# A change to a kernel

A Trainium2 kernel in Tile for eight cores. Each change is traced through the code before it is run; then its result is given, and at the end why.

## The inputs

From the reference program:

~~~python
D_MODEL = 1024
BATCH = 1
SEQ = 256
DEPTH = 2
HEAD_DIM = 64
ROPE_THETA = 10000.0
Q_BLOCK = 128
NORM_EPS = 1e-6
NEG_INF = -1e30
NSA_HEADS = 8
NSA_GROUPS = 2
NSA_HPG = NSA_HEADS // NSA_GROUPS
CMP_LEN = 32
CMP_STRIDE = 16
CMP_HIDDEN = 256
SEL_LEN = 64
SEL_TOPN = 16
WINDOW = 512
FORCE_SCORE = 1e4
RET_HEADS = 4
RET_QK_DIM = 64
RET_V_DIM = 128
RET_CHUNK = 128
FOX_HEADS = 8
D_FF = 2816
N_EXPERTS = 8
TOP_K = 2
D_FF_EXPERT = 3584
N_DENSE = (DEPTH + 1) // 2
N_MOE = DEPTH // 2
NSA_Q = NSA_HEADS * HEAD_DIM
NSA_KV = NSA_GROUPS * HEAD_DIM
RET_QK = RET_HEADS * RET_QK_DIM
RET_V = RET_HEADS * RET_V_DIM
FOX_W = FOX_HEADS * HEAD_DIM
IN_SPLITS = (NSA_Q, NSA_KV, NSA_KV, NSA_KV, NSA_KV, NSA_KV, NSA_KV, 3 * NSA_HEADS,
             RET_QK, RET_QK, RET_V, RET_V,
             FOX_W, FOX_W, FOX_W, FOX_HEADS,
             3 * D_MODEL)
D_IN = sum(IN_SPLITS)
kernel_name = 'hybrid_nsa_retention_fox_moe_block'
_drawn_inputs = setup_float32
def setup_float32(seed: int = 0) -> dict:
    key = jax.random.key(0)
    keys = iter(jax.random.split(key, 32))
    def nrm(shape, scale):
        return jax.random.normal(next(keys), shape, jnp.float32) * scale
    D = D_MODEL
    L_dh = CMP_LEN * HEAD_DIM
    return {
        'x': nrm((BATCH, SEQ, D), 1.0),
        'c': nrm((BATCH, D), 1.0),
        'ada_w': nrm((DEPTH, D, 6 * D), 0.5 * D ** -0.5),
        'ada_b': nrm((DEPTH, 6 * D), 0.02),
        'norm_mix': 1.0 + nrm((DEPTH, D), 0.02),
        'norm_ffn': 1.0 + nrm((DEPTH, D), 0.02),
        'w_in': nrm((DEPTH, D, D_IN), D ** -0.5),
        'cmp_k_pe': nrm((DEPTH, CMP_LEN, HEAD_DIM), 0.1),
        'cmp_k_w1': nrm((DEPTH, L_dh, CMP_HIDDEN), L_dh ** -0.5),
        'cmp_k_w2': nrm((DEPTH, CMP_HIDDEN, HEAD_DIM), CMP_HIDDEN ** -0.5),
        'cmp_v_pe': nrm((DEPTH, CMP_LEN, HEAD_DIM), 0.1),
        'cmp_v_w1': nrm((DEPTH, L_dh, CMP_HIDDEN), L_dh ** -0.5),
        'cmp_v_w2': nrm((DEPTH, CMP_HIDDEN, HEAD_DIM), CMP_HIDDEN ** -0.5),
        'fox_f_bias': 3.0 + nrm((DEPTH, FOX_HEADS), 0.5),
        'w_read_nsa': nrm((DEPTH, NSA_Q, D), NSA_Q ** -0.5),
        'w_read_ret': nrm((DEPTH, RET_V, D), RET_V ** -0.5),
        'w_read_fox': nrm((DEPTH, FOX_W, D), FOX_W ** -0.5),
        'w_out': nrm((DEPTH, D, D), D ** -0.5),
        'ffn_w1': nrm((N_DENSE, D, D_FF), D ** -0.5),
        'ffn_w3': nrm((N_DENSE, D, D_FF), D ** -0.5),
        'ffn_w2': nrm((N_DENSE, D_FF, D), D_FF ** -0.5),
        'router_w': nrm((N_MOE, D, N_EXPERTS), D ** -0.5),
        'moe_w1': nrm((N_MOE, N_EXPERTS, D, D_FF_EXPERT), D ** -0.5),
        'moe_w3': nrm((N_MOE, N_EXPERTS, D, D_FF_EXPERT), D ** -0.5),
        'moe_w2': nrm((N_MOE, N_EXPERTS, D_FF_EXPERT, D), D_FF_EXPERT ** -0.5),
        'final_norm': 1.0 + nrm((D,), 0.02),
    }
def setup_float32(seed=0):
    import zlib
    import numpy as np
    out = dict(_drawn_inputs(seed))
    spreads = {}
    factors = {'norm_mix': 4.91,
     'norm_ffn': 3.58,
     'cmp_k_pe': 8.0,
     'cmp_k_w2': 2.843,
     'cmp_v_pe': 6.912,
     'final_norm': 2.804}
    for name, (base, spread) in spreads.items():
        noise = np.random.default_rng([zlib.crc32(name.encode()), seed]).standard_normal(out[name].shape)
        drawn = base * np.exp(spread * noise) if base else spread * noise
        out[name] = __import__('jax').numpy.asarray(drawn.astype(out[name].dtype))
    for name, factor in factors.items():
        out[name] = (out[name] * factor).astype(out[name].dtype)
    return out
def setup_inputs():
    return {k: jnp.asarray(v).astype(jnp.bfloat16) for k, v in setup_float32(0).items()}
~~~

## The kernel

This version passes the check below. Parts that the changes do not touch are left out, as marked.

~~~python
import math
import numpy as np
import ml_dtypes
import concourse.bass as bass
from concourse import mybir
BF = mybir.dt.bfloat16
F32 = mybir.dt.float32
H = mybir.dt.float16
U16 = mybir.dt.uint16
ALU = mybir.AluOpType
ACTF = mybir.ActivationFunctionType
AX = mybir.AxisListType
AXES = ("core_a", "core_b", "hbm")
GROUPS = [list(range(8))]
EPS = 1e-6
NEG = -1e30
TMW = 352
CAP = 64
NCH = 14
PW = 262
def input_shard_spec():
    return {
# ... lines 23 to 40 left out
def _tables():
# ... lines 42 to 62 left out
    ang = np.arange(256, dtype=np.float64)[None, :] * np.tile(inv, 4)[:, None]
# ... lines 64 to 84 left out
def kernel(tc, ins, outs):
    nc = tc.nc
    pe, dve, act, pool, sp = nc.tensor, nc.vector, nc.scalar, nc.gpsimd, nc.sync
    T = {k: nc.inline_tensor(v, name="tab_" + k) for k, v in _tables().items()}
    pid = nc.partition_id()
    ORDERED = {pe.engine, dve.engine, act.engine}
    SYNC = mybir.DependencyInfo(mybir.DependencyClass.Sync, mybir.DependencyReason.DATA)
# ... lines 92 to 97 left out
    ):
# ... lines 99 to 101 left out
        def load(out, in_, split=1):
            n = out.shape[1]
            for q in range(split):
                z = slice(q * n // split, (q + 1) * n // split)
                i = sp.dma_start(out=out if split == 1 else out[:, z], in_=in_ if split == 1 else in_[:, z])
                if len(_chain) >= _depth[0]:
                    tc.add_manual_dep(i.ins, _chain[-_depth[0]].ins.name, SYNC, reason="pace")
                _chain.append(i)
        CB = 12288
        OFF = {"ada": 0, "f13": CB, "f2": 23552}
        o_ = 29696
        for nm, n in (("TM", TMW), ("KV", 128), ("A", 128), ("B", 128), ("C", 128), ("E", 64)):
            OFF[nm], o_ = o_, o_ + 16 * n
        for nm, n in (("k1", 8192), ("v1", 8192), ("k2", 256), ("v2", 256), ("RG", 2048), ("MG", 6144), ("rd", 2048), ("rr", 1024), ("wo", 2048)):
            OFF[nm], o_ = o_, o_ + n
        RING = (o_ + 31) // 32 * 32
        assert RING >= 6 * CB
        def wt(nm, shape, l):
            return rp.tile(shape, BF, name=f"{nm}_{l}", offset=OFF[nm])
        def PS(dt=F32):
            _cnt[0] += 1
            w = 512 if dt == F32 else 1024
            return pp.tile([128, w], dt, name=f"ps{_cnt[0]}", tag="ps")
        def mm(out, lhsT, rhs, start, stop):
            return pe.matmul(out, lhsT=lhsT, rhs=rhs, start=start, stop=stop)
        def warm(n):
            p = PS()
            for _ in range(n):
                mm(p[:, 0:256], identb, identb_t[:, 2:4, :], True, True)
        def tt_(name="t"):
            return tp.tile([128, 257], F32, name=name, tag="t", bufs=4)
        def rab(name="rab"):
            return tp.tile([128, 256], F32, name=name, tag="rab", bufs=4)
        rows = cp.tile([128, 128], BF, name="rows")
        nc.gpsimd.memset(rows[:], 0.0)
        ada = [None, None]
        def load_ada(l):
            w = wt("ada", [128, 8, 768], l)
            for h in range(2):
                load(
                    w[:, :, h * 384 : (h + 1) * 384],
                    ins["ada_w"][l, :, h * 384 : (h + 1) * 384].rearrange("(k p) f -> p k f", p=128),
                    2,
                )
            ada[l] = w
        sp.dma_start(out=rows[0:8, :], in_=ins["c"][0, :].rearrange("(k p) -> k p", p=128))
        identb_t = cp.tile([128, 4, 128], BF, name="cbt")
        sp.dma_start(out=identb_t[:], in_=T["cb"][:, :, :])
        load_ada(0)
        identb, cmask, _, onesb = (identb_t[:, k, :] for k in range(4))
# ... lines 152 to 160 left out
        xs = cp.tile([128, 2, 128], BF, name="xs")
        act.dma_start(out=xs[:], in_=ins["x"][0].rearrange("(j p) d -> p j d", p=128))
        identf = cp.tile([128, 128], F32, name="identf")
        act.dma_start(out=identf[:], in_=T["identf"][:, :])
        identh_t = cp.tile([128, 128], H, name="identh")
        act.dma_start(out=identh_t[:], in_=T["ch"][:, :])
        identh = identh_t[:]
        Rmf = cp.tile([128, 128], F32, name="Rmf")
        cs = cp.tile([128, 4, 256], F32, name="cs")
        U = cp.tile([128, 256], H, name="U")
        iota1 = cp.tile([128, 256], H, name="iota1")
        cmt = cp.tile([128, 2, 16], F32, name="cm")
        dec = cp.tile([128, 256], F32, name="dec")
        fb = cp.tile([128, 2], BF, name="fb")
        rw = cp.tile([128, 8, 8], BF, name="rw")
        def load_tables():
            load(cs[:], T["cs"][:, :, :])
            load(Rmf[:], T["Rm"][:, :])
            load(U[:], T["U"][:, :])
            load(fb[:], ins["fox_f_bias"][:, :].rearrange("l o -> o l").to_broadcast([128, 2]))
        def load_tables2():
            load(cmt[:], T["cm"][:, :, :])
            load(dec[:], T["dec"][bass.ds(pid * 128, 128), :])
        nhalf = cp.tile([128, 2], F32, name="nhalf")
# ... lines 185 to 187 left out
        colsb = cp.tile([128, 128], BF, name="colsb")
        dve.tensor_copy(colsb[:], rt[:, 0:128])
        cols = cp.tile([128, 32], F32, name="cols")
# ... lines 191 to 194 left out
        xT = ap.tile([128, 256], F32, name="xT", tag="xT", bufs=2)
        dve.tensor_copy(xT[:], xp[:, 0:256])
        th = tp.tile([128, 8], F32, name="thc")
        act.activation(th[:], cols[:, 0:8], ACTF.Tanh, scale=0.5)
        sc2 = tp.tile([128, 8], F32, name="sc2")
        dve.scalar_tensor_tensor(sc2[:], in0=th[:], scalar=1.0, in1=cols[:, 0:8], op0=ALU.add, op1=ALU.mult)
        scb = cp.tile([128, 8], H, name="scb")
        dve.tensor_scalar(scb[:], in0=sc2[:], scalar1=0.5, scalar2=None, op0=ALU.mult)
        _ag = [0]
        def allgather(mine, w, pool_=None, tag=None, bufs=1):
            _ag[0] += 1
            ev = (pool_ or ap).tile([128, 8, w], H, name=f"ev{_ag[0]}", tag=tag or f"ev{_ag[0]}", bufs=bufs)
            with tc.collective(replica_groups=GROUPS, shared_outs=[ev[:]], sems=1) as cc:
                (recv,) = cc.sems
                inc = cc.remote_dma_broadcast_einops(
                    ev[:].bitcast(U16), mine.bitcast(U16), remote_sem=recv, repeat="R p f -> S p R f"
                )
                cc.wait_inc(recv, inc, acquire=[ev[:]])
            return ev
        mods, shs = [None, None], [None, None]
        def mod_mm(l, mine):
            w = ada[l]
            p = PS()
            for j in range(6):
                for k in range(8):
                    mm(p[:, j : j + 1], w[:, k, j * 128 : (j + 1) * 128], scb[:, k : k + 1], k == 0, k == 7)
            dve.tensor_tensor(mine.bitcast(F32), in0=p[:, 0:6], in1=cols[:, 8 + 6 * l : 14 + 6 * l], op=ALU.add)
        def mod_fin(l, ev):
            g = cp.tile([128, 48], F32, name="modg")
            dve.tensor_copy(g[:].rearrange("p (r c) -> p r c", c=6), ev.bitcast(F32))
            m = cp.tile([128, 8], F32, name=f"mod{l}")
# ... lines 226 to 230 left out
            sh = cp.tile([128, 2, 8], H, name=f"sh{l}")
            dve.tensor_copy(sh[:, 0, :], g[:, 0:8])
            dve.tensor_tensor(sh[:, 1, :], in0=g[:, 0:8], in1=sh[:, 0, :], op=ALU.subtract)
            sh2 = cp.tile([128, 8], F32, name=f"shf{l}")
            dve.tensor_copy(sh2[:], g[:, 24:32])
            mods[l], shs[l] = m, (sh, sh2)
        modp = cp.tile([128, 12], H, name="modp")
        mod_mm(0, modp[:])
        mod_fin(0, allgather(modp[:], 12, cp)[:])
        def send_x(x, gsc, sh, low=False):
            w = PW + 258 if low else PW
            pay = ap.tile([128, w], H, name=f"pay{_ag[0]}", tag="pay")
            sq = tp.tile([128, 256], BF, name="sq")
# ... lines 244 to 260 left out
        def get_rstd(ev):
            ss = tp.tile([128, 2], F32, name="ss")
            dve.tensor_reduce(
                ss[:], in_=ev[:, :, 258:262].bitcast(F32).rearrange("p r j -> p j r"), axis=AX.X, op=ALU.add
            )
            v = tp.tile([128, 2], F32, name="var")
            dve.tensor_scalar(v[:], in0=ss[:], scalar1=1.0 / 1024, scalar2=EPS, op0=ALU.mult, op1=ALU.add)
            r = tp.tile([128, 2], F32, name="rstd", bufs=2)
            pool.tensor_tensor(r[:], in0=v[:], in1=nhalf[:], op=ALU.pow)
            return r
        def rstd_row(r):
            p = PS()
            for j in range(2):
                mm(p[:, j * 128 : (j + 1) * 128], r[:, j : j + 1].to_broadcast([128, 128]), identf[:], True, True)
            rx = tp.tile([128, 257], F32, name="rx")
            pool.memset(rx[:, 256:257], 1.0)
            act.copy(rx[:, 0:256], p[:, 0:256])
            return rx
        W = {}
        def load_in(l):
# ... lines 281 to 283 left out
            def new(nm, n):
                W[nm] = wt(nm, [128, 8, n], l)
                return W[nm]
            def ld(w, c, s, n):
                load(w[:, :, c : c + n], src[l, :, s].rearrange("(k p) f -> p k f", p=128), 1 if n < 128 else 2)
            w = new("KV", 128)
# ... lines 290 to 339 left out
        def mixing(l, ev, x, m):
            w = dict(W)
            sh = shs[l][0]
            TM = w["TM"]
            def wcol(nm, c=0):
                return lambda k: w[nm][:, k, c : c + 128]
            def proj(lhs, low=False, lo=0):
                p = PS()
                for k in range(8):
                    mm(p[lo:128, 0:257], lhs(k), ev[:, k, 0:257], k == 0, k == 7 and not low)
                if low:
                    for k in range(8):
                        mm(p[lo:128, 0:257], lhs(k), ev[:, k, PW : PW + 257], False, k == 7)
                return p
            def evac(p, rx, lo=0):
                t = tt_()
                dve.tensor_tensor(t[lo:128], in0=p[lo:128, 0:257], in1=rx[lo:128], op=ALU.mult)
                return t
            half = bass.ds((pid % 2) * 128, 128)
            def tmbias():
                bp = PS()
                for k in range(8):
                    mm(bp[:, 0:TMW], sh[:, 0, k : k + 1].to_broadcast([128, 128]), TM[:, k, :], k == 0, False)
                    mm(bp[:, 320:TMW], sh[:, 1, k : k + 1].to_broadcast([128, 128]), TM[:, k, 320:TMW], False, k == 7)
                b = tp.tile([128, TMW], F32, name="btm")
                act.copy(b[:], bp[:, 0:TMW])
                return b
            r = get_rstd(ev)
            vt = ap.tile([128, 2, 320], H, name=f"vt{l}", tag="vt")
            zg = tp.tile([128, 2, 32], F32, name="zg")
            def tmproj(j):
                p = PS()
                for k in range(8):
                    mm(p[:, 0:TMW], ev[:, k, j * 128 : (j + 1) * 128], TM[:, k, :], k == 0, False)
                    mm(p[:, 320:TMW], ev[:, k, PW + j * 128 : PW + (j + 1) * 128], TM[:, k, 320:TMW], False, k == 7)
                return p
            def zgate(j, p):
                dve.scalar_tensor_tensor(
                    zg[:, j, :], in0=p[:, 320:352], scalar=r[:, j : j + 1], in1=bias_tm[:, 320:352], op0=ALU.mult, op1=ALU.add
                )
            def vtok(j, p):
                dve.scalar_tensor_tensor(
                    vt[:, j, :], in0=p[:, 0:320], scalar=r[:, j : j + 1], in1=bias_tm[:, 0:320], op0=ALU.mult, op1=ALU.add
                )
            def rot(t, z):
                p = PS()
                mm(p[z, 0:257], Rmf[z, z], t[z, :], True, True)
                return p
            def rope_a(t, c, z):
                a = rab("ra")
                act.activation(a[z], t[z, 0:256], ACTF.Identity, bias=t[z, 256:257])
                pool.tensor_tensor(a[z], in0=a[z], in1=cs[z, c, :], op=ALU.mult)
                return a
            def rope_s(p, z):
                rbs = tp.tile([128, 1], F32, name="rbs", bufs=2)
                act.copy(rbs[z], p[z, 256:257])
                return rbs
            def rope_b(p, rbs, c, z):
                b = rab("rb")
                dve.scalar_tensor_tensor(b[z], in0=p[z, 0:256], scalar=rbs[z], in1=cs[z, c + 1, :], op0=ALU.add, op1=ALU.mult)
                return b
            def rope_o(a, b, nm, eng, z):
                o = tp.tile([128, 256], F32, name="q" + nm)
                eng.tensor_tensor(o[z], in0=a[z], in1=b[z], op=ALU.add)
                return o
            al, hi_ = slice(0, 128), slice(64, 128)
            def split(dst, src, n):
                dve.tensor_copy(dst[:, :, 0:n], src)
                dve.tensor_tensor(dst[:, :, n : 2 * n], in0=src, in1=dst[:, :, 0:n], op=ALU.subtract)
            def pairs(src, h0, nm, eng):
                x2 = tp.tile([128, 2, 256], H, name="x2" + nm)
# ... lines 411 to 419 left out
                else:
                    eng.tensor_tensor(x2[oth, 1, 1:256], in0=src[z, 1:256], in1=x2[own, 0, 0:255], op=ALU.subtract)
                    first = tp.tile([128, 1], H, name="first")
# ... lines 423 to 425 left out
            def hid_bias(nm, peoff):
                p = PS()
                for ht in range(2):
                    for j in range(16):
                        mm(p[:, ht : ht + 1], w[nm + "1"][:, j, ht * 128 : ht * 128 + 128], colsb[:, peoff + j : peoff + j + 1], j == 0, j == 15)
                b = tp.tile([128, 2], F32, name="hbias" + nm)
                act.copy(b[:], p[:, 0:2])
                return b
            def hid_mm(x2, nm):
                h = PS()
                for ht in range(2):
                    for j in range(16):
                        mm(h[:, ht * 32 : ht * 32 + 30], w[nm + "1"][:, j, ht * 128 : ht * 128 + 128], x2[:, :, 2 * j : 2 * j + 225 : 16], j == 0, j == 15)
                return h
            def hid_a(h, nm, hb_):
                hp = h[:, 0:64].rearrange("p (t n) -> p t n", n=32)
                lo = tp.tile([128, 2, 15], F32, name="cl" + nm)
                act.copy(lo[:], hp[:, :, 15:30])
                hv = tp.tile([128, 2, 15], F32, name="ch" + nm)
                for ht in range(2):
                    dve.scalar_tensor_tensor(
                        hv[:, ht], in0=hp[:, ht, 0:15], scalar=hb_[:, ht : ht + 1], in1=lo[:, ht], op0=ALU.add, op1=ALU.add
                    )
                t = tp.tile([128, 2, 15], F32, name="ct" + nm)
                act.activation(t[:], hv[:], ACTF.Tanh, scale=0.5)
                return hv, t
            def hid_b(hvt, nm):
                hv, t = hvt
                u = tp.tile([128, 2, 15], F32, name="cu" + nm)
                dve.scalar_tensor_tensor(u[:], in0=t[:], scalar=1.0, in1=hv[:], op0=ALU.add, op1=ALU.mult)
                f = tp.tile([128, 2, 15], F32, name="cf" + nm)
                dve.tensor_scalar(f[:], in0=u[:], scalar1=0.5, scalar2=None, op0=ALU.mult)
                s = tp.tile([128, 2, 30], H, name="cs" + nm)
                split(s, f[:], 15)
                return s
            def scores(q, k, fox=False):
                S = PS()
                mm(S[:, 0:128], q[:, 0:128], k[:, 0:128], True, False)
                mm(S[:, 128:384], q[:, 128:256], k[:, 0:256], False, False)
                if fox:
                    for h in range(2):
                        mm(S[:, 0:128], lneg[:, h, 0:1].to_broadcast([128, 128]), U[:, 0:128], False, False)
                        mm(S[:, 128:384], lneg[:, h, 0:1].to_broadcast([128, 128]), U[:, 0:256], False, False)
                        mm(S[:, 256:384], lneg[:, h, 1:2].to_broadcast([128, 128]), U[:, 0:128], False, False)
                mm(S[:, 0:128], identb, cmask, False, False)
                mm(S[:, 256:384], identb, cmask, False, True)
                return S
            def smax(S):
                mx = tp.tile([128, 2], F32, name="mx", bufs=2)
                dve.reduce_max(mx[:, 0:1], in_=S[:, 0:128], axis=AX.X)
                dve.reduce_max(mx[:, 1:2], in_=S[:, 128:384], axis=AX.X)
                nm = tp.tile([128, 2], F32, name="nm", bufs=2)
                dve.tensor_scalar(nm[:], in0=mx[:], scalar1=-0.125, scalar2=None, op0=ALU.mult)
                return nm
            def sexp(S, nm):
                P = tp.tile([128, 384], H, name="P", bufs=3)
                sm = tp.tile([128, 2], F32, name="sm", bufs=3)
                act.activation(P[:, 0:128], S[:, 0:128], ACTF.Exp, bias=nm[:, 0:1], scale=0.125, accum_out=sm[:, 0:1])
                act.activation(P[:, 128:384], S[:, 128:384], ACTF.Exp, bias=nm[:, 1:2], scale=0.125, accum_out=sm[:, 1:2])
                return P, sm
            def diag(sm, g, eng=dve):
                rc = tp.tile([128, 2], F32, name="rc", bufs=2)
                dve.reciprocal(rc[:], sm[:])
                if g is not None:
                    rg_ = tp.tile([128, 2], F32, name="rgt", bufs=2)
                    eng.tensor_tensor(rg_[:], in0=rc[:], in1=gate[:, :, g], op=ALU.mult)
                    rc = rg_
                D = tp.tile([128, 2, 128], H, name="D", bufs=2)
                for j in range(2):
                    eng.tensor_scalar(D[:, j, :], in0=identh, scalar1=rc[:, j : j + 1], scalar2=None, op0=ALU.mult)
                return D
            def ptrans(P, D):
                PT = PS()
                mm(PT[:, 0:128], P[:, 0:128], D[:, 0, :], True, True)
                mm(PT[:, 128:256], P[:, 128:256], D[:, 1, :], True, True)
                mm(PT[:, 256:384], P[:, 256:384], D[:, 1, :], True, True)
                return PT
            def ptcopy(PT):
                pt = tp.tile([128, 384], H, name="pt", bufs=2)
                act.copy(pt[:], PT[:, 0:384])
                return pt
            def values(pt, v, O, first, last):
                mm(O[:, 0:256], v[:, 0, :], pt[:, 0:256], first, False)
                mm(O[:, 128:256], v[:, 1, :], pt[:, 256:384], False, last)
# ... lines 510 to 530 left out
            bk = pairs(kv, 0, "k", dve)
            bv = pairs(kv, 64, "v", pool)
            sA = rope_s(rA, al)
            zgate(0, pT0)
# ... lines 535 to 537 left out
            vtok(0, pT0)
            if not early:
                hbk = hid_bias("k", 32 + l * 32)
            hk_ = hid_mm(bk, "k")
# ... lines 542 to 546 left out
            bB = rope_b(rB, sB, 2, al)
            if not early:
                hbv = hid_bias("v", 48 + l * 32)
            hv_ = hid_mm(bv, "v")
# ... lines 551 to 557 left out
            fz = tp.tile([128, 2], F32, name="fz")
            dve.tensor_scalar(
                fz[:], in0=zg[:, :, 24:32][:, :, bass.ds(pid, 1)].rearrange("p j o -> p (j o)"), scalar1=fb[:, l : l + 1], scalar2=None, op0=ALU.add
            )
            fabs = tp.tile([128, 2], F32, name="fabs")
            dve.scalar_tensor_tensor(fabs[:], in0=fz[:], scalar=-1.0, in1=fz[:], op0=ALU.mult, op1=ALU.max)
            gz = tp.tile([128, 2, 3], F32, name="gz")
            dve.tensor_copy(
                gz[:], zg[:, :, 0:24].rearrange("p j (g h) -> p j g h", h=8)[:, :, :, bass.ds(pid, 1)].rearrange("p j g o -> p j (g o)")
            )
            gth = tp.tile([128, 2, 3], F32, name="gth")
            fe = tp.tile([128, 2], F32, name="fe")
            act.activation(fe[:], fabs[:], ACTF.Exp, scale=-1.0)
            act.activation(gth[:], gz[:], ACTF.Tanh, scale=0.5)
            fl = tp.tile([128, 2], F32, name="fl")
            act.activation(fl[:], fe[:], ACTF.Ln, bias=1.0)
            fmin = tp.tile([128, 2], F32, name="fmin")
            dve.tensor_scalar(fmin[:], in0=fz[:], scalar1=0.0, scalar2=None, op0=ALU.min)
            kcp = PS()
            for ht in range(2):
                for q in range(2):
                    mm(kcp[0:64, 0:15], w["k2"][:, ht, :], hk[:, ht, q * 15 : q * 15 + 15], ht + q == 0, ht + q == 2)
            kc = tp.tile([64, 15], F32, name="kc")
# ... lines 581 to 585 left out
            vc = tp.tile([15, 64], H, name="vc")
            dve.tensor_copy(vc[:], vcp[0:15, 0:64])
            pE = proj(lambda k: w["E"][:, k, :], False, 64)
            Sc = PS()
            for j in range(2):
# ... lines 591 to 596 left out
            aE = tp.tile([128, 128], F32, name="aE")
# ... lines 598 to 600 left out
            fd = tp.tile([128, 2], F32, name="fd")
            dve.tensor_tensor(fd[:], in0=fl[:], in1=fmin[:], op=ALU.subtract)
            ln8 = tp.tile([128, 2], F32, name="ln8")
            dve.tensor_scalar(ln8[:], in0=fd[:], scalar1=8.0, scalar2=None, op0=ALU.mult)
            lneg = tp.tile([128, 2, 2], H, name="lneg")
            dve.tensor_copy(lneg[:, 0, :], ln8[:])
            dve.tensor_tensor(lneg[:, 1, :], in0=ln8[:], in1=lneg[:, 0, :], op=ALU.subtract)
            gate = tp.tile([128, 2, 3], F32, name="gate")
            dve.tensor_scalar(gate[:], in0=gth[:], scalar1=0.5, scalar2=0.5, op0=ALU.mult, op1=ALU.add)
            sc = tp.tile([128, 2, 15], F32, name="sc")
            dve.tensor_tensor(sc[:], in0=Sc[:, 0:32].rearrange("p (j n) -> p j n", n=16)[:, :, 0:15], in1=cmt[:, :, 0:15], op=ALU.add)
            cmx = tp.tile([128, 2], F32, name="cmx")
            dve.reduce_max(cmx[:], in_=sc[:], axis=AX.X)
            sd = tp.tile([128, 2, 15], F32, name="sd")
            dve.tensor_tensor(sd[:], in0=sc[:], in1=cmx[:].unsqueeze(2).to_broadcast([128, 2, 15]), op=ALU.subtract)
            Pc = tp.tile([128, 2, 15], F32, name="Pc")
            act.activation(Pc[:], sd[:], ACTF.Exp, scale=0.125)
            Sfox = scores(qA[64:128], kB[64:128], fox=True)
            Dsel = diag(Psel[1], 1, pool)
            tC = evac(pC, rx)
            rC = rot(tC, al)
# ... lines 622 to 629 left out
            bE = tp.tile([128, 128], F32, name="bE")
            dve.scalar_tensor_tensor(bE[hi_], in0=rE[hi_, half], scalar=sE[hi_], in1=cs[hi_, 1, half], op0=ALU.add, op1=ALU.mult)
            qE = tp.tile([128, 128], F32, name="qE")
# ... lines 633 to 635 left out
            I = PS()
            for kh in range(2):
                mm(I[:, kh * 128 : kh * 128 + 128], kC[hi_, kh * 128 : kh * 128 + 128], qE[hi_], True, True)
            csm = tp.tile([128, 2], F32, name="csm")
            dve.reduce_sum(csm[:], in_=Pc[:], axis=AX.X)
            crc = tp.tile([128, 2], F32, name="crc")
            dve.reciprocal(crc[:], csm[:])
            crg = tp.tile([128, 2], F32, name="crg")
            dve.tensor_tensor(crg[:], in0=crc[:], in1=gate[:, :, 0], op=ALU.mult)
            crv = tp.tile([128, 2], F32, name="crv")
            dve.tensor_tensor(crv[:], in0=crg[:], in1=cmt[:, :, 15], op=ALU.mult)
            Pn = tp.tile([128, 2, 15], H, name="Pn")
# ... lines 648 to 651 left out
            for j in range(2):
                mm(PTc[0:15, j * 128 : (j + 1) * 128], Pn[:, j, :], identh, True, True)
            mwin = smax(Swin)
            Pwin = sexp(Swin, mwin)
            im = tp.tile([128, 256], H, name="im")
            dve.tensor_tensor(im[:], in0=I[:, 0:256], in1=dec[:], op=ALU.mult)
            Dfox = diag(Pfox[1], None, pool)
            ptc = tp.tile([15, 256], H, name="ptc")
            act.copy(ptc[:], PTc[0:15, 0:256])
# ... lines 661 to 667 left out
            st = tp.tile([128, 6], F32, name="bst")
            dve.bn_stats(st[:], o[:, 0:128])
            mv = tp.tile([128, 2], F32, name="mv")
            dve.bn_aggr(mv[:], st[:])
            ve = tp.tile([128, 1], F32, name="ve")
            dve.tensor_scalar(ve[:], in0=mv[:, 1:2], scalar1=EPS, scalar2=None, op0=ALU.add)
            rs = tp.tile([128, 1], F32, name="rrs")
            pool.tensor_tensor(rs[:], in0=ve[:], in1=nhalf[:, 0:1], op=ALU.pow)
            PTwin = ptrans(Pwin[0], Dwin)
            ptwin = ptcopy(PTwin)
# ... lines 678 to 680 left out
            pay = ap.tile([128, 384], H, name=f"payo{l}", tag="payo")
            tF = evac(pF, rx)
            hb = tp.tile([128, 1], F32, name="hb", bufs=2)
            dve.tensor_scalar(hb[:], in0=tF[:, 256:257], scalar1=0.5, scalar2=None, op0=ALU.mult)
            zF = tp.tile([128, 128], F32, name="zF")
            dve.tensor_scalar(zF[:], in0=tF[:, half], scalar1=0.5, scalar2=hb[:], op0=ALU.mult, op1=ALU.add)
            hF = tp.tile([128, 128], F32, name="hF")
            act.activation(hF[:], zF[:], ACTF.Tanh)
            oc = tp.tile([128, 128], H, name="oc")
            dve.tensor_scalar(oc[:], in0=o[:, 0:128], scalar1=mv[:, 0:1], scalar2=rs[:], op0=ALU.subtract, op1=ALU.mult)
            values(ptwin, vt[:, :, 64:128], On[0:64], False, True)
            OrT = PS()
            mm(OrT[:, 0:128], oc[:], identh, True, True)
            sF = tp.tile([128, 128], F32, name="sF")
            dve.scalar_tensor_tensor(sF[:], in0=hF[:], scalar=1.0, in1=zF[:], op0=ALU.add, op1=ALU.mult)
            act.copy(pay[64:128, 0:256], Of[64:128, 0:256])
            act.copy(pay[0:64, 0:256], On[0:64, 0:256])
            dve.tensor_tensor(pay[:, 256:384], in0=OrT[:, 0:128], in1=sF[:], op=ALU.mult)
            evo = allgather(pay[:], 384, tag="evo")
            pM += [proj(wcol("MG", 128 * j)) for j in (1, 2)]
            mg = ap.tile([128, 268], H, name=f"mgd{l}", tag="mgd")
# ... lines 702 to 704 left out
            G = tp.tile([128, 3, 256], F32, name="G")
            for j in range(3):
                t = evac(pM[j], rx)
                hb = tp.tile([128, 1], F32, name="hb", bufs=2)
                dve.tensor_scalar(hb[:], in0=t[:, 256:257], scalar1=0.5, scalar2=None, op0=ALU.mult)
                act.activation(G[:, j, :], t[:, 0:256], ACTF.Tanh, bias=hb[:], scale=0.5)
                if j:
                    dve.tensor_scalar(G[:, j - 1, :], in0=G[:, j - 1, :], scalar1=0.5, scalar2=0.5, op0=ALU.mult, op1=ALU.add)
# ... lines 713 to 736 left out
            xn = ap.tile([128, 256], F32, name=f"xm{l}", tag="xT", bufs=2)
# ... lines 738 to 746 left out
        for q in range(2):
            load(f13[:, :, q, :], ins["ffn_w1" if q == 0 else "ffn_w3"][0].rearrange("(k p) f -> p k f", p=128), 4)
        load_ada(1)
        f2 = wt("f2", [128, 8, 3, 128], 0)
        w2v = ins["ffn_w2"][0].rearrange("(r u) f -> u r f", u=352)
        for t in range(3):
            n = 128 if t < 2 else 96
            load(f2[0:n, :, t, :], w2v[t * 128 : t * 128 + n])
        with tc.manual_schedule(engines=ORDERED):
            x1, evm = mixing(0, ev, xT, m)
        ev = send_x(x1, m[:, 7:8], m[:, 3:4])
        load_in(1)
        load_read(1)
        load(iota1[:], T["io"][:, :])
        load(rw[:], ins["router_w"][0].rearrange("(k p) e -> p k e", p=128))
        w13v = [ins[n][0, 0].rearrange("(k p) f -> p k f", p=128) for n in ("moe_w1", "moe_w3")]
        w2m = ins["moe_w2"][0, 0].rearrange("(t p) f -> p t f", p=128)
        def load_chunk(off, c, nm="mc", ld=load):
            w1 = rp.tile([128, 2, 8, 256], BF, name=f"{nm}1_{c}", offset=off)
            w2 = rp.tile([128, 2, 1024], BF, name=f"{nm}2_{c}", offset=off + 8192)
            for q in range(2):
                ld(w1[:, q], w13v[q][:, :, c * 256 : c * 256 + 256], 2)
            ld(w2[:], w2m[:, 2 * c : 2 * c + 2, :], 2)
            return w1, w2
        NR = 4
        slots = [RING + i * CB for i in range(NR)] + [i * CB for i in range(6)]
        chunks = [load_chunk(slots[c], c) for c in range(NR + 1)]
        with tc.manual_schedule(engines=ORDERED):
            warm(14)
            r = get_rstd(ev)
            rx = None
            evu = [ap.tile([128, 8, 256], H, name=f"evu{t}", tag="e4", bufs=3) for t in range(3)]
            us = []
            for t in range(3):
                n = 128 if t < 2 else 96
                ts = []
                for q in range(2):
                    p = PS()
                    for k in range(8):
                        mm(p[0:n, 0:257], f13[:, k, q, t * 128 : t * 128 + n], ev[:, k, 0:257], k == 0, k == 7)
                    if rx is None:
                        rx = rstd_row(r)
                    s = tt_("ft")
                    dve.tensor_tensor(s[0:n], in0=p[0:n, 0:257], in1=rx[0:n], op=ALU.mult)
                    ts.append(s)
                    if q == 0:
                        hb = tp.tile([128, 1], F32, name="hb", bufs=2)
                        dve.tensor_scalar(hb[0:n], in0=s[0:n, 256:257], scalar1=0.5, scalar2=None, op0=ALU.mult)
                        z = rab("fz")
                        act.activation(z[0:n], s[0:n, 0:256], ACTF.Identity, bias=hb[0:n], scale=0.5)
                        h = rab("fh")
                        act.activation(h[0:n], z[0:n], ACTF.Tanh)
                a = tt_("fa")
                dve.scalar_tensor_tensor(a[0:n, 0:256], in0=h[0:n], scalar=1.0, in1=z[0:n], op0=ALU.add, op1=ALU.mult)
                u = ap.tile([128, 256], H, name=f"fu{t}")
                if n < 128:
                    pool.memset(u[n:128], 0.0)
                dve.scalar_tensor_tensor(u[0:n], in0=ts[1][0:n, 0:256], scalar=ts[1][0:n, 256:257], in1=a[0:n, 0:256], op0=ALU.add, op1=ALU.mult)
                us.append(u)
            mod_fin(1, evm[:, :, 256:268])
            with tc.collective(replica_groups=GROUPS, shared_outs=[e[:] for e in evu], sems=3) as cc:
                incs = [
                    cc.remote_dma_broadcast_einops(
# ... lines 810 to 817 left out
            for t in range(3):
                n = 128 if t < 2 else 96
                for k in range(8):
                    mm(p[:, 0:256], f2[0:n, k, t, :], evu[t][0:n, k, :], t == 0 and k == 0, t == 2 and k == 7)
            x2 = ap.tile([128, 256], F32, name="x2", tag="xT", bufs=2)
            dve.scalar_tensor_tensor(x2[:], in0=p[:, 0:256], scalar=m[:, 5:6], in1=x1[:], op0=ALU.mult, op1=ALU.add)
        chunks += [load_chunk(slots[NR + 1], NR + 1)]
        m = mods[1]
        ev = send_x(x2, m[:, 6:7], m[:, 0:1], True)
        with tc.manual_schedule(engines=ORDERED):
            x3, _ = mixing(1, ev, x2, m)
        ev = send_x(x3, m[:, 7:8], m[:, 3:4], True)
        chunks += [load_chunk(slots[c], c) for c in range(NR + 2, 10)]
        chunks += [load_chunk(slots[c - 10], c) for c in range(10, NCH)]
        r = get_rstd(ev)
        lb = PS()
# ... lines 834 to 836 left out
        lbs = tp.tile([128, 8], F32, name="lbs")
        act.copy(lbs[:], lb[:, 0:8])
        gw = tp.tile([128, 2], F32, name="gw")
        mk = tp.tile([128, 2], H, name="mk")
        mkf = tp.tile([128, 2], F32, name="mkf")
        for j in range(2):
# ... lines 843 to 846 left out
            lg = tp.tile([128, 8], F32, name="lg", bufs=2)
            dve.scalar_tensor_tensor(lg[:], in0=p[:, 0:8], scalar=r[:, j : j + 1], in1=lbs[:], op0=ALU.mult, op1=ALU.add)
            m8 = tp.tile([128, 8], F32, name="m8", bufs=2)
            dve.max(m8[:], lg[:])
            own = lg[:, bass.ds(pid, 1)]
            dve.tensor_tensor(mkf[:, j : j + 1], in0=own, in1=m8[:, 1:2], op=ALU.is_ge)
            dd = tp.tile([128, 2], F32, name="dd", bufs=2)
            dve.tensor_tensor(dd[:, 0:1], in0=own, in1=m8[:, 0:1], op=ALU.subtract)
            dve.tensor_tensor(dd[:, 1:2], in0=m8[:, 1:2], in1=m8[:, 0:1], op=ALU.subtract)
            ee = tp.tile([128, 2], F32, name="ee", bufs=2)
            act.activation(ee[:], dd[:], ACTF.Exp)
            de = tp.tile([128, 1], F32, name="de", bufs=2)
            dve.tensor_scalar(de[:], in0=ee[:, 1:2], scalar1=1.0, scalar2=None, op0=ALU.add)
            r8 = tp.tile([128, 1], F32, name="r8", bufs=2)
            dve.reciprocal(r8[:], de[:])
            em = tp.tile([128, 1], F32, name="em", bufs=2)
# ... lines 863 to 871 left out
        pos = tp.tile([128, 3], F32, name="pos")
        dve.tensor_copy(pos[:], pc[:, 0:3])
        cnti = tp.tile([128, 1], mybir.dt.int32, name="cnti")
        dve.tensor_copy(cnti[:], pos[:, 2:3])
        Dg = tp.tile([128, 2, 128], H, name="Dg")
        for j in range(2):
            dve.tensor_scalar(Dg[:, j, :], in0=identh, scalar1=gw[:, j : j + 1], scalar2=None, op0=ALU.mult)
        ht = ap.tile([128, 2, 1024], H, name="ht", tag="e4", bufs=3)
        for j in range(2):
            p = PS(H)
            for k in range(8):
                pe.transpose(p[:, k * 128 : (k + 1) * 128], ev[:, k, j * 128 : (j + 1) * 128], identh)
            if j == 0:
                act.activation(ht[:, j, :], p[:], ACTF.Copy, scale=r[:, j : j + 1])
            else:
                dve.tensor_scalar(ht[:, j, :], in0=p[:], scalar1=r[:, j : j + 1], scalar2=None, op0=ALU.mult)
        sh2 = shs[1][1]
        x3s = ap.tile([128, 2, 256], H, name="x3s")
        pool.tensor_copy(x3s[:, 0, :], x3[:])
        pool.tensor_tensor(x3s[:, 1, :], in0=x3[:], in1=x3s[:, 0, :], op=ALU.subtract)
        Dg2 = tp.tile([128, 128], H, name="Dg2")
        pool.tensor_scalar(Dg2[:], in0=identh, scalar1=m[:, 5:6], scalar2=None, op0=ALU.mult)
        fp_ = PS()
        mm(fp_[:, 0:128], cols[:, 24:25].to_broadcast([128, 128]), identf[:], True, True)
        fnb = tp.tile([128, 128], F32, name="fnb")
        act.copy(fnb[:], fp_[:, 0:128])
        part = ap.tile([128, 8, 256], H, name="part", tag="e4", bufs=3)
        def expert(s0, n, get, first):
            sel = tp.tile([128, 2, CAP], H, name="sel", tag="sel")
            for j in range(2):
                dve.tensor_scalar(
                    sel[:, j, 0:n], in0=iota1[:, s0 : s0 + n], scalar1=pos[:, j : j + 1], scalar2=mkf[:, j : j + 1],
                    op0=ALU.is_equal, op1=ALU.mult,
                )
            hg = tp.tile([128, 8, CAP], H, name="hg", tag="hg")
            for q in range(2):
# ... lines 908 to 912 left out
                dve.tensor_tensor(
                    hg[:, 4 * q : 4 * q + 4, 0:n],
                    in0=p[:, 0 : 4 * n].rearrange("p (k n) -> p k n", n=n),
                    in1=sh2[:, 4 * q : 4 * q + 4].unsqueeze(2).to_broadcast([128, 4, n]),
# ... lines 917 to 921 left out
            sg = tp.tile([128, 256], H, name="sg", tag="sg")
            act.copy(sg[0:n], sp_[0:n, 0:256])
            acc = [PS(), PS()]
            def down(c, u, w2):
                for t in range(2):
                    for d in range(2):
                        mm(acc[d][0:n], u[:, t, 0:n], w2[:, t, d * 512 : (d + 1) * 512], c == 0 and t == 0, c == NCH - 1 and t == 1)
            prev = None
            for c in range(NCH):
                w1, w2 = get(c)
                p = PS()
                for q in range(2):
                    for t in range(2):
                        o_ = (2 * q + t) * n
                        for k in range(8):
                            mm(p[:, o_ : o_ + n], w1[:, q, k, t * 128 : t * 128 + 128], hg[:, k, 0:n], k == 0, k == 7)
                h = tp.tile([128, 2 * CAP], F32, name="eh", tag="eh", bufs=2)
                act.activation(h[:, 0 : 2 * n], p[:, 0 : 2 * n], ACTF.Silu)
                u = tp.tile([128, 2, CAP], H, name="eu", tag="eu", bufs=2)
                dve.tensor_tensor(
                    u[:, :, 0:n], in0=p[:, 2 * n : 4 * n].rearrange("p (t n) -> p t n", n=n),
                    in1=h[:, 0 : 2 * n].rearrange("p (t n) -> p t n", n=n), op=ALU.mult,
                )
                if prev is not None:
                    down(*prev)
                prev = (c, u, w2)
            down(*prev)
            ob = ap.tile([128, 1024], H, name="ob", tag="evo")
            act.copy(ob[0:n, 0:512], acc[0][0:n])
            dve.tensor_copy(ob[0:n, 512:1024], acc[1][0:n])
            for q in range(4):
                p = PS()
                for k in range(2):
                    kk = 2 * q + k
                    mm(p[:, k * 256 : (k + 1) * 256], ob[0:n, kk * 128 : (kk + 1) * 128], sg[0:n], True, True)
                dst = part[:, 2 * q : 2 * q + 2, :]
                src = p[:].rearrange("p (k c) -> p k c", k=2)
                if not first:
                    dve.tensor_tensor(dst, in0=src, in1=dst, op=ALU.add)
                elif q % 2 == 0:
# ... lines 962 to 964 left out
        expert(0, CAP, lambda c: chunks[c], True)
        count = nc.values_load(cnti[0:1, 0:1], min_val=0, max_val=256)
        with tc.If(count > CAP):
            for b, s0 in enumerate(range(CAP, 256, CAP)):
                def again(c, b=b):
                    return load_chunk(slots[c % 2], c, f"mx{b}", lambda o, i, n: sp.dma_start(out=o, in_=i))
                expert(s0, min(CAP, 256 - s0), again, False)
        red = ap.tile([128, 8, 256], H, name="red", tag="e4", bufs=3)
        with tc.collective(replica_groups=GROUPS, shared_outs=[red[:]], sems=1) as cc:
            (recv,) = cc.sems
            inc = cc.remote_dma_broadcast_einops(red[:], part[:], remote_sem=recv, rearrange="R P S F -> S P R F")
            cc.wait_inc(recv, inc, acquire=[red[:]])
        warm(8)
        p = PS()
        pay = ap.tile([128, 260], H, name="payf", tag="pay")
        for j in range(2):
            jc = slice(j * 128, (j + 1) * 128)
            for q in range(2):
                mm(p[:, jc], x3s[:, q, jc], identh, q == 0, False)
            for k in range(8):
                mm(p[:, jc], red[:, k, jc], Dg2[:], False, k == 7)
            sq = tp.tile([128, 128], F32, name="sqf", tag="sq")
            act.activation(sq[:], p[:, jc], ACTF.Square, accum_out=pay[:, 256 + 2 * j : 258 + 2 * j].bitcast(F32))
            dve.tensor_tensor(pay[:, jc], in0=p[:, jc], in1=fnb[:], op=ALU.mult)
        ev = allgather(pay[:], 260, tag="evo")
        ss = tp.tile([128, 2], F32, name="ss")
        dve.tensor_reduce(ss[:], in_=ev[:, :, 256:260].bitcast(F32).rearrange("p r j -> p j r"), axis=AX.X, op=ALU.add)
        v = tp.tile([128, 2], F32, name="var")
        dve.tensor_scalar(v[:], in0=ss[:], scalar1=1.0 / 1024, scalar2=EPS, op0=ALU.mult, op1=ALU.add)
        r = tp.tile([128, 2], F32, name="rstd", bufs=2)
        pool.tensor_tensor(r[:], in0=v[:], in1=nhalf[:], op=ALU.pow)
        o = ap.tile([128, 2, 1024], BF, name="o", tag="evx")
        for j in range(2):
            ov = o[:, j, :].rearrange("p (r d) -> p r d", r=8)
            iv = ev[:, :, j * 128 : (j + 1) * 128]
            act.activation(ov[:, 0:3], iv[:, 0:3], ACTF.Copy, scale=r[:, j : j + 1])
            dve.tensor_scalar(ov[:, 3:8], in0=iv[:, 3:8], scalar1=r[:, j : j + 1], scalar2=None, op0=ALU.mult)
            (sp, act)[j].dma_start(out=outs[0][0, j * 128 : (j + 1) * 128, :], in_=o[:, j, :])
~~~

## The check

Each version is built for the chip and then run in the instruction-level simulator with its race detector on. The run must end, and the outputs must be finite and agree with the reference within bounds. A version can fail by a data race, a semaphore race, a deadlock, NaN or inf, wrong values, a read of memory that it has not written, or a refusal by the build. The simulator fills memory that was never written with NaN and refuses most reads of bytes that still belong to an earlier tile. Tile gives a tile its slot at its first write; tiles of one tag take their slots in the order in which the code first writes them, while other ready work may be reordered; a deadlock over slots is found when the kernel is built. The race detector takes semaphore waits and drains, with what follows from them, as order. Queue order serves between TensorE's matmuls and transposes, except in the row-tile case below; on another engine it does not order a compute instruction's write after an earlier compute instruction's read, whatever the distance. It also counts as data races, when nothing orders them, two engines on one PSUM bank and 32-partition quadrant, reads included; two matmuls from different row tiles of one tiling mode into one bank and quadrant; and two Pool instructions in which different Q7 cores both read or both write the same 16 partitions, the cores being counted from each operand's start partition. A wait on an engine's compute instruction covers its earlier compute instructions. Most reads of SBUF or PSUM bytes last written under another tensor's name are refused, padding included.

## Change 1, to the kernel above

~~~diff
--- before.py
+++ after.py
@@ -761,12 +761,12 @@
         load(rw[:], ins["router_w"][0].rearrange("(k p) e -> p k e", p=128))
         w13v = [ins[n][0, 0].rearrange("(k p) f -> p k f", p=128) for n in ("moe_w1", "moe_w3")]
         w2m = ins["moe_w2"][0, 0].rearrange("(t p) f -> p t f", p=128)
-        def load_chunk(off, c, nm="mc", ld=load):
-            w1 = rp.tile([128, 2, 8, 256], BF, name=f"{nm}1_{c}", offset=off)
-            w2 = rp.tile([128, 2, 1024], BF, name=f"{nm}2_{c}", offset=off + 8192)
+        def load_chunk(off, c):
+            w1 = rp.tile([128, 2, 8, 256], BF, name=f"mc1_{c}", offset=off)
+            w2 = rp.tile([128, 2, 1024], BF, name=f"mc2_{c}", offset=off + 8192)
             for q in range(2):
-                ld(w1[:, q], w13v[q][:, :, c * 256 : c * 256 + 256], 2)
-            ld(w2[:], w2m[:, 2 * c : 2 * c + 2, :], 2)
+                load(w1[:, q], w13v[q][:, :, c * 256 : c * 256 + 256], 2)
+            load(w2[:], w2m[:, 2 * c : 2 * c + 2, :], 2)
             return w1, w2
         NR = 4
         slots = [RING + i * CB for i in range(NR)] + [i * CB for i in range(6)]
@@ -896,7 +896,7 @@
         fnb = tp.tile([128, 128], F32, name="fnb")
         act.copy(fnb[:], fp_[:, 0:128])
         part = ap.tile([128, 8, 256], H, name="part", tag="e4", bufs=3)
-        def expert(s0, n, get, first):
+        def gather(s0, n):
             sel = tp.tile([128, 2, CAP], H, name="sel", tag="sel")
             for j in range(2):
                 dve.tensor_scalar(
@@ -921,31 +921,27 @@
                 mm(sp_[0:n, j * 128 : (j + 1) * 128], sel[:, j, 0:n], Dg[:, j, :], True, True)
             sg = tp.tile([128, 256], H, name="sg", tag="sg")
             act.copy(sg[0:n], sp_[0:n, 0:256])
-            acc = [PS(), PS()]
-            def down(c, u, w2):
+            return hg, sg
+        def up(n, hg, w1):
+            p = PS()
+            for q in range(2):
                 for t in range(2):
-                    for d in range(2):
-                        mm(acc[d][0:n], u[:, t, 0:n], w2[:, t, d * 512 : (d + 1) * 512], c == 0 and t == 0, c == NCH - 1 and t == 1)
-            prev = None
-            for c in range(NCH):
-                w1, w2 = get(c)
-                p = PS()
-                for q in range(2):
-                    for t in range(2):
-                        o_ = (2 * q + t) * n
-                        for k in range(8):
-                            mm(p[:, o_ : o_ + n], w1[:, q, k, t * 128 : t * 128 + 128], hg[:, k, 0:n], k == 0, k == 7)
-                h = tp.tile([128, 2 * CAP], F32, name="eh", tag="eh", bufs=2)
-                act.activation(h[:, 0 : 2 * n], p[:, 0 : 2 * n], ACTF.Silu)
-                u = tp.tile([128, 2, CAP], H, name="eu", tag="eu", bufs=2)
-                dve.tensor_tensor(
-                    u[:, :, 0:n], in0=p[:, 2 * n : 4 * n].rearrange("p (t n) -> p t n", n=n),
-                    in1=h[:, 0 : 2 * n].rearrange("p (t n) -> p t n", n=n), op=ALU.mult,
-                )
-                if prev is not None:
-                    down(*prev)
-                prev = (c, u, w2)
-            down(*prev)
+                    o_ = (2 * q + t) * n
+                    for k in range(8):
+                        mm(p[:, o_ : o_ + n], w1[:, q, k, t * 128 : t * 128 + 128], hg[:, k, 0:n], k == 0, k == 7)
+            h = tp.tile([128, 2 * CAP], F32, name="eh", tag="eh", bufs=2)
+            act.activation(h[:, 0 : 2 * n], p[:, 0 : 2 * n], ACTF.Silu)
+            u = tp.tile([128, 2, CAP], H, name="eu", tag="eu", bufs=2)
+            dve.tensor_tensor(
+                u[:, :, 0:n], in0=p[:, 2 * n : 4 * n].rearrange("p (t n) -> p t n", n=n),
+                in1=h[:, 0 : 2 * n].rearrange("p (t n) -> p t n", n=n), op=ALU.mult,
+            )
+            return u
+        def down(n, acc, u, w2, first, last):
+            for t in range(2):
+                for d in range(2):
+                    mm(acc[d][0:n], u[:, t, 0:n], w2[:, t, d * 512 : (d + 1) * 512], first and t == 0, last and t == 1)
+        def scatter(n, sg, acc, first):
             ob = ap.tile([128, 1024], H, name="ob", tag="evo")
             act.copy(ob[0:n, 0:512], acc[0][0:n])
             dve.tensor_copy(ob[0:n, 512:1024], acc[1][0:n])
@@ -962,25 +958,49 @@
                     act.copy(dst, src)
                 else:
                     dve.tensor_copy(dst, src)
-        expert(0, CAP, lambda c: chunks[c], True)
+        hg, sg = gather(0, CAP)
+        acc = [PS(), PS()]
+        prev = None
+        for c in range(NCH):
+            u = up(CAP, hg, chunks[c][0])
+            if prev is not None:
+                down(CAP, acc, prev[0], prev[1], c == 1, False)
+            prev = (u, chunks[c][1])
+        down(CAP, acc, prev[0], prev[1], False, True)
+        scatter(CAP, sg, acc, True)
+        fin = PS()
+        for j in range(2):
+            for q in range(2):
+                mm(fin[:, j * 128 : (j + 1) * 128], x3s[:, q, j * 128 : (j + 1) * 128], identh, q == 0, False)
         count = nc.values_load(cnti[0:1, 0:1], min_val=0, max_val=256)
         with tc.If(count > CAP):
             for b, s0 in enumerate(range(CAP, 256, CAP)):
-                def again(c, b=b):
-                    return load_chunk(slots[c % 2], c, f"mx{b}", lambda o, i, n: sp.dma_start(out=o, in_=i))
-                expert(s0, min(CAP, 256 - s0), again, False)
+                n = min(CAP, 256 - s0)
+                hg, sg = gather(s0, n)
+                accx = rp.tile([128, 2, 512], F32, name=f"accx{b}", offset=slots[4])
+                pool.memset(accx[:], 0.0)
+                with tc.For_i(0, NCH // 2, 1) as i:
+                    for z in range(2):
+                        w1 = rp.tile([128, 2, 8, 256], BF, name=f"mx1_{b}_{z}", offset=slots[z])
+                        w2 = rp.tile([128, 2, 1024], BF, name=f"mx2_{b}_{z}", offset=slots[z] + 8192)
+                        for q in range(2):
+                            sp.dma_start(out=w1[:, q], in_=w13v[q][:, :, bass.ds(i * 512 + z * 256, 256)])
+                        sp.dma_start(out=w2[:], in_=w2m[:, bass.ds(i * 4 + z * 2, 2), :])
+                        accp = [PS(), PS()]
+                        down(n, accp, up(n, hg, w1), w2, True, True)
+                        for d in range(2):
+                            dve.tensor_tensor(accx[0:n, d], in0=accp[d][0:n], in1=accx[0:n, d], op=ALU.add)
+                scatter(n, sg, [accx[:, d] for d in range(2)], False)
         red = ap.tile([128, 8, 256], H, name="red", tag="e4", bufs=3)
         with tc.collective(replica_groups=GROUPS, shared_outs=[red[:]], sems=1) as cc:
             (recv,) = cc.sems
             inc = cc.remote_dma_broadcast_einops(red[:], part[:], remote_sem=recv, rearrange="R P S F -> S P R F")
             cc.wait_inc(recv, inc, acquire=[red[:]])
         warm(8)
-        p = PS()
+        p = fin
         pay = ap.tile([128, 260], H, name="payf", tag="pay")
         for j in range(2):
             jc = slice(j * 128, (j + 1) * 128)
-            for q in range(2):
-                mm(p[:, jc], x3s[:, q, jc], identh, q == 0, False)
             for k in range(8):
                 mm(p[:, jc], red[:, k, jc], Dg2[:], False, k == 7)
             sq = tp.tile([128, 128], F32, name="sqf", tag="sq")
~~~

### Trace

1. The diff, hunk by hunk.
 - `load_chunk`: loses `nm` and `ld`; names are `mc1_{c}`, `mc2_{c}`; always paced by `load`.
 - `expert` becomes `gather(s0, n)`: tags `sel`, `hg`, `sg`; returns `hg, sg`.
 - `up` and `down` become functions: one `PS` per `up`, tags `eh` and `eu`; `down` takes `acc`, `first`, `last`.
 - `scatter`: tag `evo`, `part`, four `PS` tiles.
 - Main path: 14 chunks into two `PS` accumulators; then a new `fin = PS()` receives four `x3s` matmuls.
 - Overflow path: `accx{b}` F32 at `slots[4]`, a `For_i` of 7 trips with two chunks each at `slots[0]` and `slots[1]`, partial sums added on VectorE.
 - Tail: `p = fin`; the `x3s` matmuls are gone from the `j` loop, and only the `red` matmuls remain.

2. Does the refactored main loop keep the accumulation flags? At c=0, `up` runs and `prev` is None. At c=1, `down(..., c == 1, False)` handles chunk 0 with first=True, so t=0 starts both banks. At c=7, chunk 6 runs with False, False. After c=13, chunk 13 runs with `False, True`. `acc[0]` and `acc[1]` are separate PSUM tiles, so neither start clears the other's bank. Closed: the flags equal the old `c == 0` and `c == NCH - 1`.

3. In `up`, four groups of n=64 columns share one bank, each with `k == 0` as its start. Each group runs k=0..7 to its end before the next start. A later start clears bits but not data, and the finished groups receive no further add. Closed by the loop order, with k innermost.

4. Overflow bounds. `bass.ds(i * 512 + z * 256, 256)`: i=0, z=0 gives 0..255; i=3, z=1 gives 1792..2047; i=6, z=1 gives 3328..3583, and the width is 3584. `bass.ds(i * 4 + z * 2, 2)`: i=6, z=1 gives 26..27 of 28. Chunk 2i+z is matched in both. `s0` takes 64, 128, 192, each with n=64. In bounds.

5. Overflow memory. `slots[4]` is byte 0; `accx` takes 2 × 512 × 4 = 4096 bytes, inside chunk 4's 12288. `slots[0]` and `slots[1]` held chunks 10 and 11. The ring slots start at `RING`, which is at least 6 × 12288, so byte 0 is disjoint from them. Are bytes read under an old name? `pool.memset(accx[:], 0.0)` writes all of `accx` before VectorE reads it. Two DMAs fill `w1[:, q]` for q=0,1 and one fills all of `w2`. Tile orders these tracked accesses against the earlier chunk reads, and `For_i` has a full barrier on the back edge by default. Closed.

6. Operands there. `dve.tensor_tensor(accx[0:n, d], in0=accp[d][0:n], in1=accx[0:n, d], ...)` has one PSUM input and one SBUF input; the Trainium skill's PSUM page permits at most one tensor input from PSUM. The memset on GpSimd is to SBUF. `scatter` gets `accx[:, d]`, a [128, 512] view, and reads rows 0:64 of it. `down(n, accp, ..., True, True)` starts at t=0 and stops at t=1 in its own two banks. Legal.

7. Does `fin`, held across the If and the collective, starve tag `ps`? The printed passing loop held two `acc` tiles while 12 further `PS` tiles came and went, so a long-lived tile does not by itself block the others. The overflow loop needs `fin`, two `accp` and one `p` live, with possible overlap. The pool's `bufs` is in left-out lines, so no exact margin can be formed; no cycle is visible.

8. Does the bank of `fin` keep its bits? The new lines are `mm(fin[:, j * 128 : (j + 1) * 128], x3s[:, q, ...], identh, q == 0, False)`. All outputs span 128 partitions in one 2 KiB bank (256 fp32 columns used). By hand:
 - j=0, q=0: start=True. The bits of the whole bank are cleared, columns 0:128 are written and their bits set.
 - j=0, q=1: start=False, added. Columns 0:128 hold x3, high part plus low part.
 - j=1, q=0: start=True on columns 128:256. The Trainium skill's PSUM page states that a first matmul clears the bits of the whole bank over the quadrants it writes, leaving data. Bits of columns 0:128 are now clear.
 - j=1, q=1: added into 128:256.

9. The tail then runs `mm(p[:, jc], red[:, k, jc], Dg2[:], False, k == 7)`. At j=0, k=0 the bits of columns 0:128 are clear, so this matmul overwrites: x3 is lost there. k=1..7 find the bits set and add. Columns 0:128 end as the gated expert sum alone, without the residual. At j=1, bits of 128:256 are still set, so that half is right.

10. Did the old order have the same hole? It ran j=0's two `x3s` and eight `red` matmuls before j=1's start, so the first half was complete when its bits were cleared. The change separates the start from its continuation. Could another schedule rescue it? `red` needs `part` and the collective, and both `x3s` pairs are written earlier in the code. If j=1's pair ran first, j=0's start would clear 128:256 instead; interleaved, the later start still strips the earlier group's bits. With both starts ahead of the `red` matmuls, one half is damaged in any such order.

11. Is it visible? Columns 0:128 are tokens 0..127 (`jc` selects tokens in `x3s`). The residual x3 is a main term of the final norm's input; both `accum_out` and `pay[:, jc]` come from `p`, so the normalized rows of those tokens change direction. The values stay finite: the expert sum is finite and EPS is added before the power. Every core does this whether or not its count exceeds 64.

12. Remaining places. `identh` and `x3s` are written before `fin`: `x3s` by two Pool instructions whose dependency Tile tracks. The same-engine matmuls into one bank keep queue order and use full rows, so no bank conflict arises among them. The If body never touches `fin`.

13. Weighing: the overflow rewrite closes on bounds, names and operands. The bank-wide clear in step 8 is certain on every core. The forecast is a run that ends with finite outputs in which the first 128 tokens lack the residual.

Verdict before the run: it gives wrong values (chance of passing: 3 in 100).

### Result

The version deadlocked.

~~~text
concourse.bass_interp.DeadlockException: Deadlock detected!
Tile ps137_3016 (needed by I-3011, BassTileConditionalBlock from kernel.py::976) is waiting for a slot of tag 'ps' of pool 'ps' (bufs=8); only 1 of that tag's slots is held (by ps136_2992), but this control-flow block can't start until as many are free as its body uses.
If the tiles on a line above must be live at the same time, raise bufs= for their tag or give some of them another tag.
Core 0, ins I-3501, InstRemoteDMABroadcastHostgenTriggerAnt from kernel.py::997 deadlocked waiting for instruction I-3485, InstTensorTensor from kernel.py::956 to complete in instruction I-3501
Core 0, ins I-3501, InstRemoteDMABroadcastHostgenTriggerAnt from kernel.py::997 deadlocked waiting for instruction I-3489, InstTensorTensor from kernel.py::956 to complete in instruction I-3501
Core 0, ins I-3502, InstRemoteWaitInc from kernel.py::998 deadlocked waiting for instruction I-3501, InstRemoteDMABroadcastHostgenTriggerAnt from kernel.py::997 to complete in instruction I-3502
Core 0, ins I-3504, InstMatmult from kernel.py::126 deadlocked waiting for instruction I-3495, InstMatmult from kernel.py::126 to start in instruction I-3504
Core 0, ins I-3505, InstMatmult from kernel.py::126 deadlocked waiting for instruction I-3504, InstMatmult from kernel.py::126 to start in instruction I-3505
~~~

## Why change 1 failed

Another version passed the same check. Against the failing version:

~~~diff
--- before.py
+++ after.py
@@ -968,10 +968,6 @@
             prev = (u, chunks[c][1])
         down(CAP, acc, prev[0], prev[1], False, True)
         scatter(CAP, sg, acc, True)
-        fin = PS()
-        for j in range(2):
-            for q in range(2):
-                mm(fin[:, j * 128 : (j + 1) * 128], x3s[:, q, j * 128 : (j + 1) * 128], identh, q == 0, False)
         count = nc.values_load(cnti[0:1, 0:1], min_val=0, max_val=256)
         with tc.If(count > CAP):
             for b, s0 in enumerate(range(CAP, 256, CAP)):
@@ -996,16 +992,20 @@
             (recv,) = cc.sems
             inc = cc.remote_dma_broadcast_einops(red[:], part[:], remote_sem=recv, rearrange="R P S F -> S P R F")
             cc.wait_inc(recv, inc, acquire=[red[:]])
+        fin = [PS(), PS()]
+        for j in range(2):
+            for q in range(2):
+                mm(fin[j][:, 0:128], x3s[:, q, j * 128 : (j + 1) * 128], identh, q == 0, False)
         warm(8)
-        p = fin
         pay = ap.tile([128, 260], H, name="payf", tag="pay")
         for j in range(2):
             jc = slice(j * 128, (j + 1) * 128)
+            p = fin[j][:, 0:128]
             for k in range(8):
-                mm(p[:, jc], red[:, k, jc], Dg2[:], False, k == 7)
+                mm(p, red[:, k, jc], Dg2[:], False, k == 7)
             sq = tp.tile([128, 128], F32, name="sqf", tag="sq")
-            act.activation(sq[:], p[:, jc], ACTF.Square, accum_out=pay[:, 256 + 2 * j : 258 + 2 * j].bitcast(F32))
-            dve.tensor_tensor(pay[:, jc], in0=p[:, jc], in1=fnb[:], op=ALU.mult)
+            act.activation(sq[:], p, ACTF.Square, accum_out=pay[:, 256 + 2 * j : 258 + 2 * j].bitcast(F32))
+            dve.tensor_tensor(pay[:, jc], in0=p, in1=fnb[:], op=ALU.mult)
         ev = allgather(pay[:], 260, tag="evo")
         ss = tp.tile([128, 2], F32, name="ss")
         dve.tensor_reduce(ss[:], in_=ev[:, :, 256:260].bitcast(F32).rearrange("p r j -> p j r"), axis=AX.X, op=ALU.add)
~~~

The fault is `fin = PS()` placed ahead of `with tc.If(count > CAP):`. Its tile, `ps136_2992` in the message, takes a slot of tag `ps` at its first matmul and keeps it until the tail's last use, after `red[:, k, jc]` has been read.

The message gives the rule: the conditional block cannot start until as many slots are free as its body uses. The pool has `bufs=8`. One pass over `b` first-writes at least ten `ps` tiles: 2 × 3 in the `For_i` body (one `up`, two `accp`) and four in `scatter`, besides those in `gather`. With one of the eight slots held, seven are free and the block still waits, so it asks for all eight.

The cycle follows. The block waits for `fin`. `fin` is freed only after matmuls that need `red`. `red` needs the broadcast I-3501, which waits for I-3485 and I-3489, both from line 956; by the diff's line numbers that is the `part` addition in `scatter`, which only the call in the block reaches.

The repair deletes the early `fin` and makes `fin = [PS(), PS()]` after the collective, so no `ps` tile is live across the block. That cures it. In the kernel before the change, the final `p = PS()` came after the collective too, and `acc` was released by the `ob` copies before the If.

On a chip. The build stops while the instructions are being ordered, so no program exists and nothing reaches a chip.

The trace in hindsight. Step 7 went wrong. It asked whether `fin` "held across the If and the collective" starves tag `ps`, then closed on the passing loop holding two `acc` tiles while 12 others came and went. That loop is straight-line code, where slots are reused one by one; an If is scheduled as one unit. Its list of `fin`, two `accp` and one `p` live counts what is live at one moment, while the block needs as many free slots as its whole body uses. Its "no cycle is visible" was not followed through `part`, `red` and the tail. The slot count needed no exact `bufs`: each `PS` tile fills a bank, the Trainium skill gives eight banks, and the printed body writes more than eight tiles. Step 12's "The If body never touches `fin`" is true of data but ignores the slot.

Step 13's finite outputs never came, as the build stopped. The bank-clear fault of steps 8 to 11 follows from the Trainium skill's PSUM rule but was not run here. The passing version does not have it: `fin[0]` and `fin[1]` lie in separate banks, each with a single start.

To carry over. When a change creates a tile before a Tile If and last uses it after, count the slots of its tag that the If body uses against those left free, and check whether the tile's release depends on the body's result.
